# A change to a kernel

A Trainium2 kernel in raw Bass. Each change is traced through the code before it is run; then its result is given, and at the end why.

## The inputs

From the reference program:

~~~python
D_MODEL = 1024
BATCH = 1
SEQ = 256
DEPTH = 2
N_EVEN = (DEPTH + 1) // 2
N_ODD = DEPTH // 2
CONV_WIDTH = 4
NORM_EPS = 1e-6
LRU_WIDTH = D_MODEL
LRU_BLOCKS = 16
LRU_BLOCK = LRU_WIDTH // LRU_BLOCKS
LRU_C = 8.0
SSD_WIDTH = D_MODEL
SSD_HEAD_DIM = 64
SSD_HEADS = SSD_WIDTH // SSD_HEAD_DIM
SSD_GROUPS = 2
SSD_STATE = 128
SSD_CHUNK = 128
SSD_CONV_CH = SSD_WIDTH + 2 * SSD_GROUPS * SSD_STATE
REC_IN = 2 * LRU_WIDTH + SSD_WIDTH + SSD_CONV_CH + SSD_HEADS
REC_OUT = LRU_WIDTH + SSD_WIDTH
ATT_HEADS = 16
ATT_HEAD_DIM = D_MODEL // ATT_HEADS
ATT_WIDTH = ATT_HEADS * ATT_HEAD_DIM
ROPE_DIM = ATT_HEAD_DIM // 4
ROPE_THETA = 500000.0
DILATED_PATTERNS = ((128, 1), (512, 4), (2048, 16))
FFN_HIDDEN = -(-8 * D_MODEL // (3 * 256)) * 256
CHUNK = 64
Q_BLOCK = 128
MLA_HEADS = 8
MLA_Q_LORA = 512
MLA_KV_LORA = 256
MLA_NOPE = 128
MLA_ROPE = 64
MLA_V = 128
MLA_WIDTH = MLA_HEADS * MLA_V
ROPE_BASE = 10000.0
RWKV_HEAD = 64
RWKV_HEADS = D_MODEL // RWKV_HEAD
GLA_HEADS = 4
def setup_inputs(seed=0):
    out = dict(first_inputs(seed))
    for name, value in second_inputs(seed + 1).items():
        if name != "x":
            out[name + "_2"] = value
    return out
def setup_inputs(seed=0):
    import zlib
    import numpy as np
    out = dict(_drawn_inputs(seed))
    spreads = {}
    factors = {'lru_b_r': 8.0,
     'lru_b_i': 8.0,
     'att_norm': 3.026,
     'att_q_norm': 5.515,
     'att_k_norm': 5.918,
     'norm_post_2': 3.047,
     'rwkv_k_a_2': 4.559,
     'rwkv_r_k_2': 4.173}
    for name, (base, spread) in spreads.items():
        noise = np.random.default_rng([zlib.crc32(name.encode()), seed]).standard_normal(out[name].shape)
        drawn = base * np.exp(spread * noise) if base else spread * noise
        out[name] = jnp.asarray(drawn.astype(out[name].dtype))
    for name, factor in factors.items():
        out[name] = (out[name] * factor).astype(out[name].dtype)
    return out
~~~

## The kernel

This version passes the check below. Parts that the changes do not touch are left out, as marked.

~~~python
from contextlib import ExitStack
import numpy as np
import concourse.bass as bass
from concourse import mybir
F32 = mybir.dt.float32
F32R = mybir.dt.float32r
I32 = mybir.dt.int32
ALU = mybir.AluOpType
ACT = mybir.ActivationFunctionType
AX = mybir.AxisListType.X
P = 128
T = 256
TT = T // P
D = 1024
DK = D // P
# ... lines 16 to 19 left out
CH = 64
CAUSAL = P + T
# ... lines 22 to 48 left out
    chunks = np.where(k // CH <= q // CH, 0.0, 1e30)
# ... lines 50 to 70 left out
    at, n = {}, 0
    for name, a in parts.items():
        at[name] = (n, n + a.shape[1])
# ... lines 74 to 85 left out
    at, pack, row = {}, 0, 0
# ... lines 87 to 89 left out
        at[name] = (pack, row, n)
# ... lines 91 to 103 left out
        self.sem, self.counts = sem, {}
    def due(self, eng, n=1):
        k = self.counts[id(eng)] = self.counts.get(id(eng), 0) + n
        return k
# ... lines 108 to 117 left out
def program(nc, A, out, stop=None):
    with ExitStack() as ctx:
        def sem(name):
            return Count(ctx.enter_context(nc.semaphore(name)))
        def flat(x):
            return x.rearrange("p a b -> p (a b)")
# ... lines 124 to 131 left out
        X_SHIFT, H_SHIFT, HIDDEN_SHIFT = (16, 16), (16, 16), (48, 48)
# ... lines 133 to 136 left out
        def buf(*shape):
            n = int(np.prod(shape))
            at = place[0]
            place[0] += n
            assert place[0] <= AR, ("the arena is too small", place[0])
            v = common[:, at:at + n] if at < COMMON else arena[:, at - COMMON:at - COMMON + n]
            if len(shape) == 2:
                v = v.rearrange("p (a b) -> p a b", a=shape[0])
            if len(shape) == 3:
                v = v.rearrange("p (a b c) -> p a b c", a=shape[0], b=shape[1])
            return v
# ... lines 148 to 154 left out
        def rounded(*shape, at=None):
            n = int(np.prod(shape))
            if at is None:
                at = aligned()
                place[0] += n
            assert COMMON <= at and at + n <= AR, ("the arena is too small", at)
            views_made[0] += 1
            with ExitStack() as room:
                if at > COMMON:
                    room.enter_context(nc.sbuf_tensor(f"below_{views_made[0]}", [P, at - COMMON], F32))
                v = room.enter_context(nc.sbuf_tensor(f"rounded_{views_made[0]}", [P, n], F32R))
            return shaped(v[:, :], shape)
# ... lines 167 to 177 left out
        def const(name):
            return cst[:, CONST_AT[name][0]:CONST_AT[name][1]]
        ident, ones, ones64, half, tri = (const(n) for n in ("ident", "ones", "ones64", "half", "tri"))
        cols = buf(PACKS * P)
        def col(name, i=0, n=1):
            name, _, l = name.partition("/")
            pack, row, rows = VEC_AT[name]
            at = pack * P + row + i + (int(l) * (rows // 2) if l else 0)
            return cols[:, at:at + n]
# ... lines 187 to 246 left out
        MX, SM = [buf(TT) for _ in range(2)], [buf(TT) for _ in range(4)]
# ... lines 248 to 256 left out
        lent = place[0]
# ... lines 258 to 260 left out
        UNIT_RAW, UNIT_LOW = zip(*[in_place(UNIT) for _ in range(RAWS)])
        assert place[0] == base + WHOLE
        M, M_LOW = in_place(DK, T)
        GT = buf(DK, T)
        XOUT = flat(M).rearrange("p (t d) -> p t d", t=TT)
        GPRE, GPOST = ([m[:, n * 8:n * 8 + 8] for m in MODS] for n in (1, 2))
        WL, GL = buf(T + 1), buf(T)
# ... lines 268 to 272 left out
        QN, KN, ZM, OM, SQM = (buf(DK, T) for _ in range(5))
        ROTM = OM[:, 0:4]
        VM = buf(TT, D)
        at_scores = place[0]
        MSC, MPR, MPT = ([buf(CAUSAL) for _ in range(n)] for n in (2, 3, 2))
        MMX, MSM = [buf(TT) for _ in range(2)], [buf(TT) for _ in range(3)]
# ... lines 279 to 295 left out
        OG_HIGH = rounded(DK, T)
        place[0] = second_base
        raw = [buf(DK, T + 1) for _ in range(3)]
        R_LOW = rounded(DK, T, at=aligned() + DK * T)
        KQ, KR_, BDF = buf(2, DK, T), buf(DK, T), buf(DK, T)
        KKDD, R = KQ[:, 0], KQ[:, 1]
        AA, SW, CC = BDF, KKDD, raw[2][:, :, 1:]
# ... lines 303 to 310 stand in the diff
        ST = [buf(DK, CH) for _ in range(2 * TT)]
        at_products = place[0]
# ... lines 313 to 315 left out
        place[0] = max(after_products, after_preparation)
        AN = [None, buf(16, CH)]
        ECEND = buf(DK, 4)
        KAI, KEPT = buf(8), buf(24)
        assert place[0] <= AR
        place[0] = after_preparation
        R_HIGH = rounded(DK, T)
# ... lines 323 to 337 left out
        KKD, V_, BONUS = (x[:, :, 0:T] for x in raw)
        KFACTOR = flat(W2).rearrange("p (a b) -> p a b", a=DK)
# ... lines 340 to 348 left out
        taken = [sem("half_taken_a"), sem("half_taken_b")]
# ... lines 350 to 354 left out
        vector_step, scalar_step = sem("vector_step_done"), sem("scalar_step_done")
# ... lines 356 to 377 left out
        decays = sem("decays")
        fronts_zeroed = sem("fronts_zeroed")
# ... lines 380 to 385 left out
        head_rms = sem("head_rms")
        head_squares = sem("head_squares")
        heads_out = sem("heads_out")
# ... lines 389 to 398 left out
        lora_gates = sem("lora_gates")
        lora_mixed = sem("lora_mixed")
        lora_ready = sem("lora_ready")
# ... lines 402 to 419 left out
        rms_ready = sem("rms_ready")
        rows_landed = sem("rows_landed")
# ... lines 422 to 427 stand in the diff
        act_squares, squares_added = sem("act_squares"), sem("squares_added")
        ssd_conv_done = sem("ssd_conv_done")
# ... lines 430 to 487 left out
        def halves(s, job):
            return (job.at + job.n + 1 - s) // 2
# ... lines 490 to 500 left out
            def through(self, more=0):
                return self.first + self.units - 1 + more
# ... lines 503 to 522 left out
        def multiply_units(job, units=None, pieces=None, after=None):
            units = list(range(job.units) if units is None else units)
            if pieces:
                first_units_by_pieces(job, *pieces)
                units = units[2:]
            for i in units:
                multiply_unit(job, i)
                if after:
                    after(i)
# ... lines 532 to 592 left out
        def high_act(through):
            while high_by_act[0] and high_by_act[0][0] <= through:
                high_parts(act, lambda to, frm: act.activation(to, frm, ACT.Copy), high_by_act[0].pop(0), unit_high_s)
        def split_v(through):
            while split_left[0] and split_left[0][0] <= through:
                u = split_left[0].pop(0)
                done = unit_high if job_of[u].high == "vector" else unit_high_s
                if done is unit_high:
                    high_parts(dve, dve.tensor_copy, u, unit_high)
                dve.wait_ge(done.sem, done.due(dve))
                raw = raw_view(job_of[u], u, UNIT_RAW)
                dve.tensor_tensor(raw_view(job_of[u], u, UNIT_LOW), raw, high_view(job_of[u], u).bitcast(F32), ALU.subtract)\
                   .then_inc(unit_low.sem, 1)
        def take_units(eng, job, step, before=None, only=None):
            for i in range(job.n) if only is None else only:
                if before:
                    before(i)
                s = (job.at + i) % 2
                eng.wait_ge(unit_used.sem, job.done(i))
                step(i, psum[s].rearrange("p (a b) -> p a b", a=2), taken[s].sem, (job.at + i) // 2)
        def high_before(job, more):
            return lambda i: high_act(job.done(i) - 1 + more)
        def split_before(job, more):
            return lambda i: split_v(job.done(i) - 1 + more)
# ... lines 617 to 622 left out
        def two(dst, i, lo=0, n=T):
            if isinstance(i, int):
                return dst[:, 2 * i:2 * i + 2, lo:lo + n]
            return dst[:, bass.ds(i * 2, 2), lo:lo + n]
# ... lines 627 to 630 left out
        def keep(dst, func, lo=0):
            return lambda i, bank, done, rounds: act.activation(two(dst, i, lo), bank, func).then_inc(done, 1)
        def keep_tokens(dst):
            return lambda i, bank, done, rounds: act.activation(tokens(dst, i), bank, ACT.Copy).then_inc(done, 1)
        def add_to_x(i, bank, done, rounds):
            dve.tensor_tensor(two(X, i), bank, two(X, i), ALU.add).then_inc(done, 1)
# ... lines 637 to 763 left out
        def softplus_v(x, a, b, c, dst, meanwhile=None):
# ... lines 765 to 834 left out
        def second_jobs(l):
# ... lines 836 to 838 left out
            ukv = A["mla_w_ukv_2"][l].rearrange("(k p) (h c) -> p k h c", p=P, c=256)
# ... lines 840 to 842 left out
            def proj(name, n, high=None, at=0):
                return Stream(n, 2 * n, HX if high else H, columns(w, IN_AT[name] + at * COLS), high=high)
            def merge(name, rhs, high=None):
                return Stream(4, 8, rhs, columns(A[name][l], 0), high=high)
# ... lines 847 to 852 left out
            def head_loads(v, kt, heads, lo, c):
                return lambda i, slot: [(slot[:, k, :].rearrange("p (h c) -> p h c", h=heads),
                                         v[:, k, i * heads:(i + 1) * heads, lo:lo + c]) for k in range(kt)]
            QX, KX = (CQ_HIGH, CQ_LOW), (CKV_HIGH, CKV_LOW)
            return {
                "cq": proj("cq", 2, "vector"), "ckv": proj("ckv", 1, "vector"),
# ... lines 859 to 861 left out
                "mz": proj("mz", 4, "vector"), "ga": proj("ga", 4, "vector"),
                "uqn": Stream(4, 4, QX, head_loads(uq, 4, 2, 0, 128), kt=4, width=COLS, high="vector", per=4),
# ... lines 864 to 871 stand in the diff
                "ro": merge("rwkv_w_o_2", (R_HIGH, R_LOW), "scalar"),
                "gv": Stream(4, 8, HX, gv_loads, kt=4, width=COLS, high="vector", by_token=True),
                "gz": proj("gz", 4, "vector"), "gc": proj("gc", 4, "scalar"),
                "go": merge("gla_w_o_2", (OG_HIGH, OG_LOW), "scalar"),
                "out": merge("w_out_2", (M_HIGH, M_LOW), "scalar"),
            }
        second = [second_jobs(l) for l in range(2)]
        at = 0
# ... lines 880 to 883 left out
        at, job_of = 0, []
# ... lines 885 to 893 left out
        def native_pieces_pe(job, ks, ready):
            s, rounds = job.at % 2, job.at // 2
            for k in ks:
                if k == 0:
                    for i in range(2):
                        pe.wait_ge(unit_landed[(job.first + i) % RAWS].sem, landed_units(job.first + i))
                    pe.wait_ge(taken[s].sem, rounds)
                pe.wait_ge(ready.sem, ready.due(pe))
                for i in range(2):
                    last = pe.matmul(psum[s][:, i * T:i * T + T], raw_view(job, job.first + i, UNIT_RAW)[:, k, :], job.rhs[:, k, :],
                                     start=(i, k) == (0, 0), stop=k == job.kt - 1, skip_group_check=True)
                    if k == job.kt - 1:
                        last.then_inc(unit_used.sem, 1)
        def attend_pe(heads, score, value, turned, taken, meanwhile):
            for i in range(heads + 4):
# ... lines 909 to 912 left out
                if 3 <= i < heads + 3:
# ... lines 914 to 916 left out
                if i >= 4:
                    pe.wait_ge(probs_turned.sem, probs_turned.due(pe))
                    bank, free, done = taken.fill()
                    pe.wait_ge(free.sem, free.due(pe))
                    pt = turned[1][(i - 4) % 2]
# ... lines 922 to 928 stand in the diff
                    dve.wait_ge(full.sem, full.due(dve))
                    dve.scalar_tensor_tensor(sc[i % 2], bank[:, 0:CAUSAL], -scale, mask, ALU.mult, ALU.add)\
                       .then_inc(free.sem, 1)
                    dve.wait_ge(free.sem, free.due(dve))
                    for t in range(TT):
                        sig = scores_ready if t else vector_step
                        dve.tensor_reduce(mx[i % 2][:, t:t + 1], sc[i % 2][:, ROWS[t]], axis=AX, op=ALU.min)\
                           .then_inc(sig.sem, 1)
                        dve.wait_ge(sig.sem, sig.due(dve))
                if 1 <= i <= heads:
                    dve.wait_ge(probs_ready.sem, probs_ready.due(dve))
                    sums = sm[(i - 1) % 3]
                    dve.reciprocal(sums, sums)\
                       .then_inc(sums_inverted.sem, 1)
                    dve.wait_ge(sums_inverted.sem, sums_inverted.due(dve))
                if i >= 4 and take:
# ... lines 945 to 950 stand in the diff
                for t in range(TT):
                    scaled_rows = pr[i % 3][:, ROWS[t]]
                    gp.tensor_scalar(scaled_rows, scaled_rows, sm[i % 3][:, t:t + 1], None, ALU.mult)\
                      .then_inc(probs_scaled.sem, 1)
        def attend_act(heads, sc, pr, pt, mx, sm, meanwhile):
            for i in range(heads + 4):
                if 3 <= i < heads + 3:
# ... lines 958 to 963 left out
                if i < heads:
                    act.wait_ge(scores_ready.sem, scores_ready.due(act))
                    n = i % 2
                    for t in range(TT):
                        sig = probs_ready if t else scalar_step
                        act.activation(pr[i % 3][:, ROWS[t]], sc[n][:, ROWS[t]], ACT.Exp, bias=mx[n][:, t:t + 1],
                            scale=-1.0, accum_out=sm[i % 3][:, t:t + 1])\
# ... lines 971 to 974 left out
        def pair_scores_of_heads_pe(p):
            pair = [vbanks.fill() for _ in range(2)]
# ... lines 977 to 1016 left out
        def attend_pairs_v():
# ... lines 1018 to 1033 left out
            def take(p):
# ... lines 1035 to 1039 left out
                dve.nop().then_inc(heads_out.sem, 1)
# ... lines 1041 to 1057 left out
        def attend_pairs_act():
            def exponentials(h):
                act.wait_ge(scores_ready.sem, scores_ready.due(act))
                for t in range(TT):
                    sig = probs_ready if t else scalar_step
                    act.activation(PR[h % 4][:, ROWS[t]], SC[h % 2][:, ROWS[t]], ACT.Exp, bias=MX[h % 2][:, t:t + 1],
                        scale=-1.0, accum_out=SM[h % 4][:, t:t + 1])\
# ... lines 1065 to 1305 left out
        def mla_pe(j, l):
# ... lines 1307 to 1314 left out
            pe.matmul(bank[:, 0:T], const("mla_rot"), KR[:, 0, :], start=True, stop=True).then_inc(done, 1)
# ... lines 1316 to 1323 left out
            for k in range(0, 4, 2):
                bank, free, done = vbanks.fill()
                pe.wait_ge(free.sem, free.due(pe))
                pe.matmul(bank, const("mla_rot"), flat(QR[:, k:k + 2, :]), start=True, stop=True).then_inc(done, 1)
# ... lines 1328 to 1331 left out
            def score(h, bank):
                for t in range(TT):
                    here = slice(t * P, t * P + P)
# ... lines 1335 to 1337 left out
            def meanwhile(i):
                if i == 1:
                    multiply_units(j["ukv"], range(1, 2))
                if i == 3:
                    for s in range(2):
                        pe.wait_ge(taken[s].sem, (j["ukv"].at + 2 + 1 - s) // 2)
# ... lines 1344 to 1356 stand in the diff
                pe.wait_ge(free.sem, free.due(pe))
            return [bank for bank, _, _ in pair], [done for _, _, done in pair]
        feat = [slice(e * CH, e * CH + CH) for e in range(2)]
        def tile_of(x, t):
            return x[:, :, t * P:t * P + P]
        def lower_scores_pe(t):
            kkd, bd = tile_of(KKDD, t), tile_of(BDF, t)
# ... lines 1364 to 1559 left out
        def lora_pair_pe(k):
            bank, done = fill_both(abanks)
            for n in range(2):
                for e in range(2):
                    last = pe.matmul(bank[e][:, n * T:n * T + T], flat(W2)[feat[e], (k + n) * P:(k + n) * P + P], WL[feat[e], 1:], start=True, stop=True)
                    if n:
# ... lines 1566 to 1582 stand in the diff
            multiply_units(j["gb0"])
            pe.wait_ge(tile_operands.sem, tile_operands.due(pe))
            chunk_tiles_pe(j)
# ... lines 1586 to 1866 left out
        def ssd_decays_v(t, through=None):
# ... lines 1868 to 2091 left out
        def scaled_halves_v(job, dst, more, only):
            def step(i, bank, done, rounds):
                dve.tensor_tensor(two(dst, i), bank, over(STAT[:, 0, :], 2, T), ALU.mult).then_inc(done, 1)
            take_units(dve, job, step, split_before(job, more), only)
            for s in range(2):
                dve.wait_ge(taken[s].sem, (job.at + only[-1] + 2 - s) // 2)
        def norm_heads_v(x, gain):
            dve.wait_ge(head_rms.sem, head_rms.due(dve))
# ... lines 2100 to 2185 left out
        def merge_v(job, tmp, more, after=None):
            def step(i, bank, done, rounds):
# ... lines 2188 to 2191 left out
                dve.tensor_tensor(two(M, i), two(M, i), tile, ALU.add).then_inc(merged.sem, 1)
# ... lines 2193 to 2196 left out
        def mix_lora_v(j, l):
            dve.wait_ge(taken[0].sem, halves(0, j["gl"]))
            dve.wait_ge(taken[1].sem, halves(1, j["gl"]))
            before = SQR[:, 0, :]
            dve.tensor_tensor(before, WL[:, 0:T], WL[:, 1:T + 1], ALU.subtract)\
               .then_inc(vector_step.sem, 1)
            dve.wait_ge(vector_step.sem, vector_step.due(dve))
            dve.scalar_tensor_tensor(before, before, col(f"rwkv_mu_2/{l}", 24), WL[:, 1:T + 1], ALU.mult, ALU.add)\
               .then_inc(vector_step.sem, 1)
            dve.wait_ge(vector_step.sem, vector_step.due(dve))
            dve.tensor_copy(WL[:, 1:T + 1], before)\
               .then_inc(lora_mixed.sem, 1)
            dve.wait_ge(lora_mixed.sem, lora_mixed.due(dve))
        def mla_v(j, l):
            n2 = lambda n: f"{n}_2/{l}"
# ... lines 2212 to 2233 left out
            for x, nt in ((KR, 1), (QR, 4)):
# ... lines 2235 to 2255 left out
                if x is KR:
# ... lines 2257 to 2261 left out
            dve.wait_ge(taken[1].sem, halves(1, j["mz"]))
            def take(h, bank, free):
                dve.tensor_tensor(OM[:, h, :], bank, ZM[:, h, :], ALU.mult)\
# ... lines 2265 to 2276 stand in the diff
            dve.wait_ge(sig.sem, sig.due(dve))
        KAPPA = float(np.exp(np.float64(-0.5)))
        def keep_v(dst, bank, free):
# ... lines 2280 to 2283 left out
        def level_v(t, n, half):
            for e in range(2):
                bank, full, free = vbanks.empty()
                dve.wait_ge(full.sem, full.due(dve))
                dve.copy_predicated(IU[t][:, half * 4:half * 4 + 4, e, 0, :], over(const(f"level{n}"), 4, CH).bitcast(I32),
# ... lines 2289 to 2297 left out
        def first_level_v(t, half):
            for e in range(2):
                bank, full, free = vbanks.empty()
                dve.wait_ge(full.sem, full.due(dve))
                mask = const("level0_upto").rearrange("p (x c) -> p x c", x=2).unsqueeze(1).to_broadcast([P, 4, 2, CH]).bitcast(I32)
# ... lines 2303 to 2312 left out
        def later_scores_v(t, half):
            for e in range(2):
                bank, full, free = vbanks.empty()
                dve.wait_ge(full.sem, full.due(dve))
                mask = const("before_upto").rearrange("p (x c) -> p x c", x=2).unsqueeze(1).to_broadcast([P, 4, 2, CH])
# ... lines 2318 to 2333 left out
        def first_inverse_values_v():
            early, late = slice(0, CH), slice(CH, P)
            pair = [vbanks.empty() for _ in range(2)]
# ... lines 2337 to 2353 left out
        def state_values_v(c):
            rows = slice(c * CH, c * CH + CH)
            for e in range(2):
                bank, full, free = vbanks.empty()
                dve.wait_ge(full.sem, full.due(dve))
                heads = slice(e * DK, e * DK + DK)
# ... lines 2360 to 2375 left out
        def tile_out_v(t):
            pair = [vbanks.empty() for _ in range(2)]
# ... lines 2378 to 2398 left out
        def norm_rows_v():
            dve.wait_ge(head_rms.sem, head_rms.due(dve))
# ... lines 2401 to 2424 left out
        def chunk_tiles_v(j):
# ... lines 2426 to 2439 left out
            dve.tensor_tensor(HX[1], H, HX[0].bitcast(F32), ALU.subtract)\
# ... lines 2441 to 2445 left out
            state_values_v(1)
            split_v(j["gq"].first)
# ... lines 2448 to 2500 stand in the diff
                dve.tensor_scalar(flat(SQR[:, k:k + 2, :]), bank, 1e-24, None, ALU.max)\
# ... lines 2502 to 2507 stand in the diff
            add_before_v(R, raw[1], receptance_mixed)
            split_v(j["v"].first + 3)
            dve.tensor_tensor(RK, R, KR_, ALU.mult)\
               .then_inc(vector_step.sem, 1)
            dve.wait_ge(vector_step.sem, vector_step.due(dve))
            split_v(j["v"].first + 4)
            dve.tensor_tensor(RK, RK, along(col(n2("rwkv_r_k"), 0, 8), DK, T), ALU.mult)\
# ... lines 2515 to 2552 stand in the diff
            dve.wait_ge(vector_step.sem, vector_step.due(dve))
            dve.memset(flat(ST[0]), 0.0)\
# ... lines 2555 to 2588 left out
        def gate_in_v(j, l):
            n2 = lambda n: f"{n}_2/{l}"
# ... lines 2591 to 2616 left out
        def gla_v(j, l):
            n2 = lambda n: f"{n}_2/{l}"
# ... lines 2619 to 2698 left out
        def layer_scales_v(l):
            n2 = lambda n: f"{n}_2/{l}"
# ... lines 2701 to 2772 left out
        def take_in_act():
            logarithms_act()
            act.dma_start(cst[:, 0:FIRST_CONST], A["const"][:, 0:FIRST_CONST]).then_inc(first_constants.sem, 16)
# ... lines 2776 to 2778 left out
        def load_rows_and_constants():
# ... lines 2780 to 2786 left out
            sp.dma_start(cst[:, FIRST_CONST:], A["const"][:, FIRST_CONST:]).then_inc(later_constants.sem, 16)
# ... lines 2788 to 2807 left out
        def keep_and_tap(raw, dst, w, b, half=0):
            def step(i, bank, done, rounds):
                i += half
                act.activation(two(raw, i, 3), bank, ACT.Copy).then_inc(done, 1)
# ... lines 2812 to 2946 left out
        def head_scales_act(through=None):
# ... lines 2948 to 2955 left out
            act.activation(flat(RS), flat(RS), ACT.Exp, scale=-0.5)\
               .then_inc(head_rms.sem, 1)
            act.wait_ge(head_rms.sem, head_rms.due(act))
# ... lines 2959 to 3001 left out
        def mla_act(j, l):
# ... lines 3003 to 3020 left out
            take_units(act, j["ga"], keep(GT, ACT.Sigmoid), high_before(j["ga"], 2))
            take_units(act, j["uqn"], keep(QN, ACT.Copy), high_before(j["uqn"], 2))
            take_units(act, j["uqr"], keep(QR, ACT.Copy), high_before(j["uqr"], 2))
            take_units(act, j["ukn"], keep(KN, ACT.Copy), high_before(j["ukn"], 2))
# ... lines 3025 to 3042 stand in the diff
                for gate, name, (bank, full, free) in zip((SW, AA), ("rwkv_w0", "rwkv_a0"), pair):
                    act.wait_ge(full.sem, full.due(act))
                    for n in range(2):
                        last = act.activation(gate[:, k + n, :], bank[:, n * T:n * T + T], ACT.Sigmoid, bias=col(n2(name), k + n))
                    last.then_inc(free.sem, 1)
                    act.wait_ge(free.sem, free.due(act))
                act.nop().then_inc(lora_gates.sem, 1)
            def keep_shares(ahead, here, mu):
                def step(i, bank, done, rounds):
                    for n in (2 * i, 2 * i + 1):
                        act.activation(ahead[:, n, 1:], bank[:, n % 2, :], ACT.Copy, scale=col(n2("rwkv_mu"), mu + n))
                        last = act.activation(here[:, n, :], bank[:, n % 2, :], ACT.Copy, scale=KEPT[:, mu + n:mu + n + 1])
# ... lines 3055 to 3074 stand in the diff
            act.activation(E1, CC, ACT.Exp, scale=-KAPPA)\
               .then_inc(scalar_step.sem, 1)
# ... lines 3077 to 3106 stand in the diff
            take_units(act, j["v"], keep_v_, only=range(2, 3))
            for k in range(0, DK, 2):
# ... lines 3109 to 3114 left out
            high_act(j["gb0"].first + 1)
            take_units(act, j["v"], keep_v_, only=range(3, 4))
            high_act(j["gb0"].first + 2)
            act.wait_ge(taken[0].sem, halves(0, j["mo"]))
            act.wait_ge(taken[1].sem, halves(1, j["mo"]))
# ... lines 3120 to 3192 left out
            act.activation(ROW_RSTD, ROW_RSTD, ACT.Exp, scale=-0.5)\
               .then_inc(head_rms.sem, 1)
            act.wait_ge(head_rms.sem, head_rms.due(act))
# ... lines 3196 to 3204 left out
        def gla_act(j, l):
# ... lines 3206 to 3232 left out
            act.activation(EL, flat(GC).rearrange("p (c t) -> p c t", t=CH)[:, :, CH - 1], ACT.Exp,
                scale=1.0 / 16)\
# ... lines 3235 to 3284 left out
        def _(_a):
# ... lines 3286 to 3293 left out
            for l in range(2):
# ... lines 3295 to 3305 left out
                def square_and_scale(i, bank, done, rounds):
                    act.activation(two(SQM, i), bank, ACT.Square).then_inc(act_squares.sem, 1)
# ... lines 3308 to 3405 left out
~~~

## The check

Each version is built for the chip and then run in the instruction-level simulator with its race detector on. The run must end, and the outputs must be finite and agree with the reference within bounds. A version can fail by a data race, a semaphore race, a deadlock, NaN or inf, wrong values, a read of memory that it has not written, or a refusal by the build. The simulator fills memory that was never written with NaN and refuses most reads of bytes that still belong to an earlier tile.

## Change 1, to the kernel above

~~~diff
--- before.py
+++ after.py
@@ -303,8 +303,11 @@
         tile_base = place[0]
         heads_of = lambda x: x.rearrange("p (h c) -> p h c", h=16)
         W2 = buf(16, P)
-        E1, E2, SQR = buf(DK, T), buf(DK, T), buf(DK, T)
+        SQR, E2, E1 = buf(DK, T), buf(DK, T), buf(DK, T)
         after_preparation = place[0]
+        om_at = after_preparation - DK * T
+        om_at += (lent + X_SHIFT[0] - om_at) % 64
+        OM_HIGH, OM_LOW = (rounded(DK, T, at=om_at + n * DK * T) for n in range(2))
         place[0] = tile_base
         INV_UB = [buf(2, 16, CH) for _ in range(TT)]
         KV_UV = [buf(2, 16, CH), flat(raw[0])[:, 0:2 * 16 * CH].rearrange("p (x h c) -> p x h c", x=2, h=16)]
@@ -422,6 +425,7 @@
         scores_ready = sem("scores_ready")
         rows_out, rows_squared, rows_summed = sem("rows_out"), sem("rows_squared"), sem("rows_summed")
         receptance_mixed = sem("receptance_mixed")
+        heads_high, heads_split = sem("heads_high"), sem("heads_split")
         rows_normed, rows_turned = sem("rows_normed"), sem("rows_turned")
         second_begins = sem("second_begins")
         squares_ready = sem("squares_ready")
@@ -864,8 +868,7 @@
                 "uqr": Stream(2, 2, QX, head_loads(uq, 4, 4, 128, 64), kt=4, width=COLS, high="vector", per=4),
                 "ukn": Stream(4, 2, KX, head_loads(ukv, 2, 4, 0, 128), kt=2, width=2 * COLS, high="vector", per=2),
                 "ukv": Stream(4, 2, KX, head_loads(ukv, 2, 4, 128, 128), kt=2, width=2 * COLS, high="vector", per=2, by_token=True),
-                "mo": merge("mla_w_o_2", OM),
-                "k": proj("k", 4, "scalar"), "r": proj("r", 4, "scalar"), "v": proj("v", 4, "scalar"),
+                "k": proj("k", 4, "scalar"), "mo": merge("mla_w_o_2", (OM_HIGH, OM_LOW), "scalar"), "r": proj("r", 4, "scalar"), "v": proj("v", 4, "scalar"),
                 "gb0": proj("gb", 2, "scalar"), "gb1": proj("gb", 1, at=2), "gb2": proj("gb", 1, at=3),
                 "rz0": proj("rz", 2), "rz1": proj("rz", 1, "scalar", at=2), "rz2": proj("rz", 1, "scalar", at=3),
                 "gq": proj("gq", 2, "scalar"), "gk": proj("gk", 2, "scalar"),
@@ -922,7 +925,7 @@
                     pe.matmul(bank[:, 0:T], value(i - 4, 0), pt[:, 0:T], start=True, stop=False)
                     pe.matmul(bank[:, P:T], value(i - 4, 1), pt[:, T:CAUSAL], start=False, stop=True).then_inc(done, 1)
                 meanwhile(i)
-        def attend_v(heads, scale, mask, sc, mx, sm, take):
+        def attend_v(heads, scale, mask, sc, mx, sm, take, meanwhile):
             for i in range(heads + 4):
                 if i < heads:
                     bank, full, free = vbanks.empty()
@@ -945,6 +948,7 @@
                     bank, full, free = vbanks.empty()
                     dve.wait_ge(full.sem, full.due(dve))
                     take(i - 4, bank[:, 0:T], free)
+                meanwhile(i)
         def attend_g(heads, pr, sm):
             for i in range(heads):
                 gp.wait_ge(sums_inverted.sem, sums_inverted.due(gp))
@@ -1344,13 +1348,9 @@
                 if i == 7:
                     pe.wait_ge(taken[0].sem, halves(0, j["ukv"]))
                     pe.wait_ge(taken[1].sem, halves(1, j["ukv"]))
-                if i == 9:
-                    native_pieces_pe(j["mo"], range(4), heads_out)
-                if i == 10:
-                    native_pieces_pe(j["mo"], range(4, 6), heads_out)
+                if i in (9, 10):
+                    multiply_units(j["k"], range(i - 9, i - 8))
             attend_pe(8, score, lambda h, s: VM[:, s, h * P:h * P + P], (MPR, MPT), vbanks, meanwhile)
-            native_pieces_pe(j["mo"], range(6, 8), heads_out)
-            multiply_units(j["mo"], range(2, 8))
         def fill_both(banks):
             pair = [banks.fill() for _ in range(2)]
             for _, free, _ in pair:
@@ -1566,17 +1566,19 @@
                         last.then_inc(done[e], 1)
         def rwkv_pe(j):
             pe.wait_ge(layer_raw.sem, layer_raw.due(pe, DK))
-            multiply_units(j["k"], range(1))
+            multiply_units(j["k"], range(2, 5))
             pe.wait_ge(lora_ready.sem, lora_ready.due(pe))
             pe.wait_ge(lora_weights.sem, lora_weights.due(pe, 32))
             lora_pair_pe(0)
-            for i in range(1, 4):
+            for i in range(5, 8):
                 multiply_units(j["k"], range(i, i + 1))
-                lora_pair_pe(2 * i)
-            multiply_units(j["k"], range(4, 8))
-            multiply_units(j["r"], range(6))
+                lora_pair_pe(2 * i - 8)
+            pe.wait_ge(heads_out.sem, heads_out.due(pe, 8))
+            pe.wait_ge(heads_split.sem, heads_split.due(pe, 2))
+            multiply_units(j["mo"])
+            multiply_units(j["r"], range(2))
             head_sums_pe(SQR, DK, vbanks)
-            multiply_units(j["r"], range(6, 8))
+            multiply_units(j["r"], range(2, 8))
             multiply_units(j["v"], range(6))
             head_sums_pe(RK, DK, abanks)
             multiply_units(j["v"], range(6, 8))
@@ -2265,12 +2267,37 @@
                    .then_inc(free.sem, 1)
                 dve.wait_ge(free.sem, free.due(dve))
                 dve.nop().then_inc(heads_out.sem, 1)
-            attend_v(8, 192 ** -0.5, const("chunks"), MSC, MMX, MSM, take)
-            mix_lora_v(j, l)
-            dve.wait_ge(taken[0].sem, halves(0, j["ga"]))
-            dve.wait_ge(taken[1].sem, halves(1, j["ga"]))
+            def meanwhile(i):
+                if i == 8:
+                    begin_delta_v(l)
+                    split_v(j["k"].first)
+                if i == 9:
+                    split_v(j["k"].first + 1)
+                if i == 10:
+                    split_v(j["k"].first + 2)
+                    low_heads_v(slice(0, 6))
+            attend_v(8, 192 ** -0.5, const("chunks"), MSC, MMX, MSM, take, meanwhile)
+            split_v(j["k"].first + 3)
+            low_heads_v(slice(6, 8))
+        def low_heads_v(heads):
+            dve.wait_ge(heads_high.sem, heads_high.due(dve))
+            dve.tensor_tensor(OM_LOW[:, heads, :], OM[:, heads, :], OM_HIGH[:, heads, :].bitcast(F32), ALU.subtract)\
+               .then_inc(heads_split.sem, 1)
+        def begin_delta_v(l):
+            dve.tensor_scalar(KEPT, col(f"rwkv_mu_2/{l}", 0, 24), -1.0, 1.0, ALU.mult, ALU.add)\
+               .then_inc(vector_step.sem, 1)
+            dve.wait_ge(vector_step.sem, vector_step.due(dve))
+            dve.tensor_scalar(KAI, col(f"rwkv_k_a_2/{l}", 0, 8), -1.0, 1.0, ALU.mult, ALU.add)\
+               .then_inc(vector_step.sem, 1)
+            dve.wait_ge(vector_step.sem, vector_step.due(dve))
+            for x in raw:
+                sig = fronts_zeroed if x is raw[2] else vector_step
+                dve.memset(x[:, :, 0:1], 0.0)\
+                   .then_inc(sig.sem, 1)
+                dve.wait_ge(sig.sem, sig.due(dve))
+        def gate_heads_v(j, only):
             take_units(dve, j["mo"], lambda i, bank, done, rounds:
-                  dve.tensor_tensor(two(M, i), bank, two(GT, i), ALU.mult).then_inc(done, 1), split_before(j["mo"], 2))
+                  dve.tensor_tensor(two(M, i), bank, two(GT, i), ALU.mult).then_inc(done, 1), None, only)
         def add_before_v(dst, src, sig):
             dve.tensor_tensor(dst, dst, src[:, :, 0:T], ALU.add)\
                .then_inc(sig.sem, 1)
@@ -2448,53 +2475,50 @@
             tile_out_v(1)
         def rwkv_v(j, l):
             n2 = lambda n: f"{n}_2/{l}"
-            dve.wait_ge(taken[0].sem, halves(0, j["mo"]))
-            dve.wait_ge(taken[1].sem, halves(1, j["mo"]))
-            dve.tensor_scalar(KEPT, col(n2("rwkv_mu"), 0, 24), -1.0, 1.0, ALU.mult, ALU.add)\
-               .then_inc(vector_step.sem, 1)
-            dve.wait_ge(vector_step.sem, vector_step.due(dve))
-            for x in raw:
-                sig = fronts_zeroed if x is raw[2] else vector_step
-                dve.memset(x[:, :, 0:1], 0.0)\
-                   .then_inc(sig.sem, 1)
-                dve.wait_ge(sig.sem, sig.due(dve))
-            dve.tensor_scalar(KAI, col(n2("rwkv_k_a"), 0, 8), -1.0, 1.0, ALU.mult, ALU.add)\
-               .then_inc(vector_step.sem, 1)
-            dve.wait_ge(vector_step.sem, vector_step.due(dve))
-            split_v(j["k"].first + 3)
-            for i in range(4):
-                split_v(j["k"].first + 4 + i)
+            def scans(pair):
                 dve.wait_ge(lora_gates.sem, lora_gates.due(dve))
-                for k in (2 * i, 2 * i + 1):
+                for k in (2 * pair, 2 * pair + 1):
                     dve.tensor_tensor_scan(CC[:, k, :], const("run"), SW[:, k, :], 0.0, ALU.mult, ALU.add)\
                        .then_inc(vector_step.sem, 1)
                     dve.wait_ge(vector_step.sem, vector_step.due(dve))
+            split_v(j["k"].first + 4)
+            mix_lora_v(j, l)
+            split_v(j["k"].first + 6)
+            scans(0)
+            split_v(j["k"].through())
+            scans(1)
+            split_v(j["mo"].first)
+            scans(2)
+            split_v(j["mo"].first + 2)
+            dve.wait_ge(taken[0].sem, halves(0, j["k"]))
+            dve.wait_ge(taken[1].sem, halves(1, j["k"]))
+            add_before_v(KR_, raw[0], vector_step)
+            scans(3)
+            split_v(j["mo"].first + 3)
             dve.tensor_tensor(SW, CC, SW, ALU.subtract)\
                .then_inc(cumulated.sem, 1)
             dve.wait_ge(cumulated.sem, cumulated.due(dve))
-            split_v(j["r"].first)
-            for k in range(DK):
-                dve.tensor_scalar(KFACTOR[:, k, :], AA[:, k, :], col(n2("rwkv_k_a"), k), KAI[:, k:k + 1], ALU.mult, ALU.add)\
-                   .then_inc(vector_step.sem, 1)
-                kfactors = vector_step.due(dve)
-            split_v(j["r"].first + 2)
-            dve.wait_ge(taken[0].sem, halves(0, j["k"]))
-            dve.wait_ge(taken[1].sem, halves(1, j["k"]))
-            add_before_v(KR_, raw[0], vector_step)
-            split_v(j["r"].first + 3)
+            dve.wait_ge(taken[0].sem, halves(0, j["ga"]))
+            dve.wait_ge(taken[1].sem, halves(1, j["ga"]))
+            gate_heads_v(j, range(1))
+            split_v(j["mo"].first + 5)
             dve.tensor_tensor(KKD, KR_, along(col(n2("rwkv_k_k"), 0, 8), DK, T), ALU.mult)\
                .then_inc(vector_step.sem, 1)
             dve.wait_ge(vector_step.sem, vector_step.due(dve))
-            split_v(j["r"].first + 4)
+            gate_heads_v(j, range(1, 2))
+            split_v(j["mo"].through())
             dve.tensor_tensor(SQR, KKD, KKD, ALU.mult)\
                .then_inc(head_squares.sem, 1)
             dve.wait_ge(head_squares.sem, head_squares.due(dve))
-            split_v(j["r"].first + 6)
-            dve.wait_ge(vector_step.sem, kfactors)
+            gate_heads_v(j, range(2, 3))
+            split_v(j["r"].first)
+            dve.wait_ge(lora_gates.sem, lora_gates.due(dve))
             dve.tensor_tensor(KR_, KR_, KFACTOR, ALU.mult)\
                .then_inc(vector_step.sem, 1)
             dve.wait_ge(vector_step.sem, vector_step.due(dve))
-            split_v(j["r"].through())
+            split_v(j["r"].first + 1)
+            gate_heads_v(j, range(3, 4))
+            split_v(j["r"].first + 3)
             for k in range(0, DK, 2):
                 bank, full, free = vbanks.empty()
                 dve.wait_ge(full.sem, full.due(dve))
@@ -2502,6 +2526,20 @@
                    .then_inc(free.sem, 1)
                 dve.wait_ge(free.sem, free.due(dve))
             dve.nop().then_inc(guarded_squares.sem, 1)
+            split_v(j["r"].first + 5)
+            dve.wait_ge(head_rms.sem, head_rms.due(dve))
+            dve.tensor_tensor(KKD, KKD, SQR, ALU.mult)\
+               .then_inc(vector_step.sem, 1)
+            dve.wait_ge(vector_step.sem, vector_step.due(dve))
+            split_v(j["r"].first + 6)
+            dve.tensor_tensor(BDF, KKD, AA, ALU.mult)\
+               .then_inc(vector_step.sem, 1)
+            dve.wait_ge(vector_step.sem, vector_step.due(dve))
+            split_v(j["v"].first + 1)
+            dve.wait_ge(decays.sem, decays.due(dve))
+            dve.scalar_tensor_tensor(KKDD, KKD, -1.0, SW, ALU.mult, ALU.mult)\
+               .then_inc(vector_step.sem, 1)
+            dve.wait_ge(vector_step.sem, vector_step.due(dve))
             split_v(j["v"].first + 2)
             dve.wait_ge(taken[0].sem, halves(0, j["r"]))
             dve.wait_ge(taken[1].sem, halves(1, j["r"]))
@@ -2515,38 +2553,25 @@
                .then_inc(head_squares.sem, 1)
             dve.wait_ge(head_squares.sem, head_squares.due(dve))
             split_v(j["v"].first + 5)
-            dve.wait_ge(head_rms.sem, head_rms.due(dve))
-            dve.tensor_tensor(KKD, KKD, SQR, ALU.mult)\
+            dve.tensor_tensor(BDF, BDF, E2, ALU.mult)\
                .then_inc(vector_step.sem, 1)
             dve.wait_ge(vector_step.sem, vector_step.due(dve))
             split_v(j["v"].first + 6)
-            dve.tensor_tensor(BDF, KKD, AA, ALU.mult)\
+            dve.tensor_tensor(R, R, E1, ALU.mult)\
                .then_inc(vector_step.sem, 1)
             dve.wait_ge(vector_step.sem, vector_step.due(dve))
             split_v(j["v"].through())
-            dve.wait_ge(decays.sem, decays.due(dve))
-            dve.tensor_tensor(R, R, E1, ALU.mult)\
-               .then_inc(vector_step.sem, 1)
-            dve.wait_ge(vector_step.sem, vector_step.due(dve))
-            split_v(j["gb0"].first)
-            dve.scalar_tensor_tensor(KKDD, KKD, -1.0, SW, ALU.mult, ALU.mult)\
-               .then_inc(vector_step.sem, 1)
-            dve.wait_ge(vector_step.sem, vector_step.due(dve))
-            split_v(j["gb0"].first + 1)
-            dve.tensor_tensor(BDF, BDF, E2, ALU.mult)\
+            dve.tensor_tensor(KR_, KR_, E2, ALU.mult)\
+               .then_inc(vector_step.sem, 1)
+            dve.wait_ge(vector_step.sem, vector_step.due(dve))
+            dve.tensor_copy(ECEND, E1.rearrange("p k (c t) -> p k c t", t=CH)[:, :, :, CH - 1])\
                .then_inc(vector_step.sem, 1)
             dve.wait_ge(vector_step.sem, vector_step.due(dve))
             split_v(j["gb0"].first + 2)
-            dve.tensor_tensor(KR_, KR_, E2, ALU.mult)\
-               .then_inc(vector_step.sem, 1)
-            dve.wait_ge(vector_step.sem, vector_step.due(dve))
-            split_v(j["gb0"].through())
-            dve.tensor_copy(ECEND, E1.rearrange("p k (c t) -> p k c t", t=CH)[:, :, :, CH - 1])\
-               .then_inc(vector_step.sem, 1)
-            dve.wait_ge(vector_step.sem, vector_step.due(dve))
             dve.wait_ge(taken[0].sem, halves(0, j["v"]))
             dve.wait_ge(taken[1].sem, halves(1, j["v"]))
             add_before_v(V_, raw[2], vector_step)
+            split_v(j["gb0"].through())
             dve.wait_ge(bonus_sums.sem, bonus_sums.due(dve, 4))
             dve.tensor_tensor(BONUS, RK, V_, ALU.mult)\
                .then_inc(vector_step.sem, 1)
@@ -3025,18 +3050,22 @@
             take_units(act, j["ukv"], keep_tokens(VM), high_before(j["ukv"], 2), only=range(2))
             def meanwhile(i):
                 if i == 2:
-                    take_units(act, j["ukv"], keep_tokens(VM), high_before(j["ukv"], 2), only=range(2, 4))
+                    take_units(act, j["ukv"], keep_tokens(VM), high_before(j["ukv"], 0), only=range(2, 4))
+                if 8 <= i <= 10:
+                    high_act(j["k"].first + i - 8)
+                if i == 10:
+                    high_heads_act(slice(0, 6), 6 if l else DK + 6)
+            def high_heads_act(heads, n):
+                act.wait_ge(heads_out.sem, heads_out.due(act, n))
+                act.activation(OM_HIGH[:, heads, :], OM[:, heads, :], ACT.Copy)\
+                   .then_inc(heads_high.sem, 1)
             attend_act(8, MSC, MPR, MPT, MMX, MSM, meanwhile)
+            high_act(j["k"].first + 4)
+            high_heads_act(slice(6, 8), 2)
         def rwkv_act(j, l):
             n2 = lambda n: f"{n}_2/{l}"
-            act.wait_ge(taken[j["mo"].at % 2].sem, j["mo"].at // 2 + 1)
             act.dma_start(flat(W2)[0:64, 0:D], A["rwkv_w2_2"][l]).then_inc(lora_weights.sem, 16)
             act.dma_start(flat(W2)[64:128, 0:D], A["rwkv_a2_2"][l]).then_inc(lora_weights.sem, 16)
-            act.wait_ge(lora_mixed.sem, lora_mixed.due(act))
-            act.activation(WL[0:64, 1:], WL[0:64, 1:], ACT.Tanh)\
-               .then_inc(lora_ready.sem, 1)
-            act.wait_ge(lora_ready.sem, lora_ready.due(act))
-            high_act(j["k"].first + 2)
             act.wait_ge(fronts_zeroed.sem, fronts_zeroed.due(act))
             def lora_pair_act(k):
                 pair = [abanks.empty() for _ in range(2)]
@@ -3055,20 +3084,34 @@
                     last.then_inc(done, 1)
                 return step
             keep_k, keep_r, keep_v_ = keep_shares(raw[0], KR_, 8), keep_shares(raw[1], R, 0), keep_shares(raw[2], V_, 16)
-            high_act(j["k"].first + 3)
+            high_act(j["k"].first + 5)
+            take_units(act, j["k"], keep_k, only=range(1))
+            act.wait_ge(heads_split.sem, heads_split.due(act, 2))
+            take_units(act, j["k"], keep_k, only=range(1, 2))
+            act.wait_ge(lora_mixed.sem, lora_mixed.due(act))
+            act.activation(WL[0:64, 1:], WL[0:64, 1:], ACT.Tanh)\
+               .then_inc(lora_ready.sem, 1)
+            act.wait_ge(lora_ready.sem, lora_ready.due(act))
+            high_act(j["k"].first + 6)
             lora_pair_act(0)
-            high_act(j["k"].first + 4)
-            take_units(act, j["k"], keep_k, only=range(1))
+            high_act(j["k"].through())
             lora_pair_act(2)
-            high_act(j["k"].first + 5)
+            take_units(act, j["k"], keep_k, only=range(2, 3))
+            high_act(j["mo"].first)
             lora_pair_act(4)
-            high_act(j["k"].first + 6)
-            take_units(act, j["k"], keep_k, only=range(1, 2))
+            high_act(j["mo"].first + 2)
+            take_units(act, j["k"], keep_k, only=range(3, 4))
             lora_pair_act(6)
-            high_act(j["k"].through())
-            take_units(act, j["k"], keep_k, only=range(2, 3))
-            high_act(j["r"].first + 2)
-            take_units(act, j["k"], keep_k, only=range(3, 4))
+            def key_factors_act(ks):
+                for k in ks:
+                    act.activation(KFACTOR[:, k, :], AA[:, k, :], ACT.Identity, bias=KAI[:, k:k + 1], scale=col(n2("rwkv_k_a"), k))\
+                       .then_inc(scalar_step.sem, 1)
+                act.wait_ge(scalar_step.sem, scalar_step.due(act, len(ks)))
+            high_act(j["mo"].first + 3)
+            key_factors_act(range(4))
+            high_act(j["mo"].first + 4)
+            key_factors_act(range(4, 8))
+            act.nop().then_inc(lora_gates.sem, 1)
             high_act(j["r"].first + 3)
             logarithms_act()
             act.wait_ge(cumulated.sem, cumulated.due(act))
@@ -3077,30 +3120,30 @@
             act.wait_ge(scalar_step.sem, scalar_step.due(act))
             high_act(j["r"].first + 4)
             take_units(act, j["r"], keep_r, only=range(1))
-            high_act(j["r"].first + 6)
-            act.activation(E2, CC, ACT.Exp, scale=KAPPA)\
-               .then_inc(scalar_step.sem, 1)
-            act.wait_ge(scalar_step.sem, scalar_step.due(act))
-            take_units(act, j["r"], keep_r, only=range(1, 2))
-            high_act(j["r"].through())
-            take_units(act, j["r"], keep_r, only=range(2, 3))
-            high_act(j["v"].first + 1)
             act.wait_ge(guarded_squares.sem, guarded_squares.due(act))
             act.activation(flat(SQR), flat(SQR), ACT.Ln)\
                .then_inc(scalar_step.sem, 1)
             act.wait_ge(scalar_step.sem, scalar_step.due(act))
-            high_act(j["v"].first + 2)
-            take_units(act, j["r"], keep_r, only=range(3, 4))
-            high_act(j["v"].first + 3)
+            high_act(j["r"].first + 5)
             act.activation(flat(SQR), flat(SQR), ACT.Exp, scale=-0.5)\
                .then_inc(head_rms.sem, 1)
             act.wait_ge(head_rms.sem, head_rms.due(act))
+            high_act(j["r"].first + 6)
+            take_units(act, j["r"], keep_r, only=range(1, 2))
+            act.activation(E2, CC, ACT.Exp, scale=KAPPA)\
+               .then_inc(scalar_step.sem, 1)
+            act.wait_ge(scalar_step.sem, scalar_step.due(act))
+            high_act(j["r"].through())
+            take_units(act, j["r"], keep_r, only=range(2, 3))
+            high_act(j["v"].first + 1)
+            act.activation(flat(SW), flat(SW), ACT.Exp, scale=-KAPPA)\
+               .then_inc(decays.sem, 1)
+            act.wait_ge(decays.sem, decays.due(act))
+            high_act(j["v"].first + 2)
+            take_units(act, j["r"], keep_r, only=range(3, 4))
             high_act(j["v"].first + 4)
             act.wait_ge(receptance_mixed.sem, receptance_mixed.due(act))
             take_units(act, j["v"], keep_v_, only=range(1))
-            act.activation(flat(SW), flat(SW), ACT.Exp, scale=-KAPPA)\
-               .then_inc(decays.sem, 1)
-            act.wait_ge(decays.sem, decays.due(act))
             high_act(j["v"].first + 6)
             take_units(act, j["v"], keep_v_, only=range(1, 2))
             high_act(j["v"].through())
~~~

### Trace

1. Hunks in order.
 - Arena: E1 and SQR swap places; OM_HIGH and OM_LOW (`rounded(DK, T)`, 2048 floats each) are laid from near `after_preparation - DK*T`.
 - New semaphores `heads_high`, `heads_split`.
 - Job order becomes k, mo, r, v; mo takes the split pair.
 - `attend_v` gains `meanwhile`.
 - `mla_pe` multiplies k units 0 and 1 at i = 9, 10; `rwkv_pe` does k 2..7, mo, then r.
 - DVE: `begin_delta_v` (KEPT, KAI, raw fronts) and k splits move into attention; `low_heads_v`, `gate_heads_v`; `rwkv_v` is reordered.
 - ACT: `high_heads_act`, `key_factors_act`, `rwkv_act` reordered; the W2 load loses its wait on `taken`.

2. Sizes. From `tile_base`, W2 is 0..2048, SQR 2048..4096, E2 4096..6144, E1 6144..8192. `om_at` is 6144 plus 0 to 63, so OM_HIGH lies in E1 and at most 63 floats beyond; OM_LOW ends at most 63 + 2048 past `after_preparation`. R_HIGH is also 2048 floats from an aligned `after_preparation` and already fits. SQR and E2 stay below OM_HIGH, which lets SQR be written while mo is multiplied. The swap does that work.

3. Does E1's exponential overwrite OM_HIGH while PE reads it? ACT writes E1 after `high_act(j["r"].first + 3)` and `cumulated`. PE issues mo before r. The high part of r unit 3 needs a reused slot, so with up to four slots mo unit 7 has been used; the slot count and the wait in `high_parts` are left out. Nothing printed shows an overlap.

4. Who writes OM_HIGH and OM_LOW before the read? ACT copies heads 0..5 after `heads_out.due(act, n)`, n = 14 for l = 0 and 6 for l = 1, then two more. Each layer's attention posts 8, after `free` has been waited for. The first extra DK = 8 matches eight pair takes in the first program, as `take(p)` posts one each; that loop is partly left out. DVE waits `heads_high` 1 and then 2, and posts `heads_split` after each subtraction. PE waits `heads_out` 8 and `heads_split` 2 before `multiply_units(j["mo"])`. PE formerly consumed 4 + 2 + 2 = 8 `heads_out` per layer, so its count is unchanged. Closed.

5. SW and AA are written by ACT over second-half memory that may hold OM. ACT waits `heads_split` by 2 before `lora_pair_act(0)`, so both reads of OM by DVE have completed; PE now reads only the split pair.

6. W2 load. The removed wait proved attention over. Directly before `rwkv_act`, `high_heads_act(slice(6, 8), 2)` waits for head 7's output, which follows the last value matmul. That replaces it. `key_factors_act` overwrites W2 after `lora_pair_act(6)`, whose `full` waits follow the last LoRA matmul. Closed.

7. Fronts of `raw` are zeroed at i = 8, after take(4), while heads 5 to 7 still read ZM. Does raw[2] overlie ZM? raw[2] begins 2 * 2056 = 4112 past `second_base`, its fronts 4112 + 257k, the last at 5911. ZM starts two 2048 buffers after QN. If QN began at `second_base`, fronts 5397, 5654 and 5911 would fall in ZM heads 5, 6 and 7; if QN began 536 or more floats later, none would. The lines before QN, and the one that sets `second_base`, are left out. QN and KN are no longer needed: all eight scores have been consumed by i = 7. This remains the open risk.

8. KEPT and KAI are written at i = 8 and lie past `max(after_products, after_preparation)` by 1024 + 32 floats. OM_LOW reaches at most 2111 past `after_preparation`. `at_products` equals 4096 + 2048 + 2048 = 8192, the same as `after_preparation`, so the products must occupy about 1055 floats or more; their lines are left out. No overlap can be established. ACT reads both only after `fronts_zeroed`, which DVE posts after those writes were waited for.

9. Deadlock by hand, with two slots assumed. ACT highs k0 by i = 8, DVE splits k0 at i = 8, PE uses it at i = 9; the same for k1 and k2 a trip later. PE k4 needs k item 0 taken: ACT takes it after high k5, which needs only k3 used. DVE splits k4, then mixes the LoRA; ACT tanh releases PE's LoRA pair. DVE `split_v(k.first + 6)` meets ACT's high k6, issued before pair 0. DVE scans(0) meets pair 0. k7's split follows, and PE k7 comes before pair 6. The middle closes.

10. mo units 4, 5 need item 0 taken by `gate_heads_v(j, range(1))`, issued after scans(3), for which ACT's pair 6 depends on mo0 only. Units 6, 7 follow gate 1; r0, r1 follow gate 2, r2 follows gate 3. ACT's long `high_act(r.first + 3)` comes after the fifth `lora_gates` increment, so DVE's `lora_gates` wait before `KR_ * KFACTOR` does not depend on it. DVE `split_v(r.first + 3)` needs r1 used, which precedes `head_sums_pe(SQR)`. ACT's guarded wait is met before DVE needs high r5. No cycle.

11. Later data waits. E1 and E2 complete before `decays`, which DVE waits for before using either. BDF overwrites AA after the `lora_gates` wait that follows the key factors. KKDD overwrites SW in place after `decays`. The removed wait on mo's `taken` covered the M writes for the later merges; DVE's wait for `halves(s, j["r"])` requires higher counts on the same semaphores, hence covers mo.

12. Operand rules. ACT Identity with [P,1] scale and bias is affine, as the Trainium skill's ScalarE page says: `func(scale * in + bias)`. OM_HIGH and OM_LOW are F32R tensors written by ACT and DVE in SBUF, read by PE. `layer_raw` is now waited for after k0 and k1; its producers are left out, while HX already fed the cq and ckv jobs.

13. Weighing. No printed line shows a missing producer, a lost count or a cycle. The riskiest new access is the OM_HIGH/OM_LOW read by mo, closed by `heads_split.due(pe, 2)`. The raw-front memset against ZM, finite wrong values if it strikes, and KEPT against OM_LOW depend on unseen placement. The forecast is that the version passes, with those placements as its doubt.

Verdict before the run: it passes the check (chance of passing: 64 in 100).

### Result

The version passed the check. It also gave the right result on a Trainium2 chip.

## Why change 1 passed

A near version deadlocked:

~~~text
DeadlockException: Deadlock detected!
simulate(): machine quiescent with 44 timeline(s) still parked — deadlock:
  core 0 I-17621: parked on SemWait { wait: SyncWait { sync_type: semaphore, id: 217, ant_name: Some("heads_high"), wait_mode: sem_ge_imm, wait_value: Some(3), wait_reg: None }, receive_overhead_ns: 7 }
  core 0 I-20653: parked on SemWait { wait: SyncWait { sync_type: semaphore, id: 178, ant_name: Some("heads_out"), wait_mode: sem_ge_imm, wait_value: Some(30), wait_reg: None }, receive_overhead_ns: 8 }
[cut]
~~~

From that version to this one:

~~~diff
--- before.py
+++ after.py
@@ -3055,5 +3055,5 @@
                     high_act(j["k"].first + i - 8)
                 if i == 10:
-                    high_heads_act(slice(0, 6), 8 + 6)
+                    high_heads_act(slice(0, 6), 6 if l else DK + 6)
             def high_heads_act(heads, n):
                 act.wait_ge(heads_out.sem, heads_out.due(act, n))
~~~

It holds most narrowly at the count on `heads_out`. `due(act, n)` adds to a running target per engine, so each call must bring the target at least to the post of the last head it reads, and never beyond what DVE can post without it. DVE posts 8 per second-half attention, by `dve.nop().then_inc(heads_out.sem, 1)` in `take`; the first program's pair attention posts likewise, evidently 8 in all, once, before l = 0.

The line `high_heads_act(slice(0, 6), 6 if l else DK + 6)`, with the later call `high_heads_act(slice(6, 8), 2)`, gives ACT the targets 14, 16, 22 and 24: the 8 old posts plus six heads, two more, then 6 and 2 in layer 1.

The near version asked `8 + 6` in both layers: 14, 16, then 30. Its message shows that wait, `heads_out` at 30, against at most 24 posts by this count; 14 + 2 + 14 = 30 is ACT's third target there. The other parked wait, `heads_high` at 3, is likely DVE's first `low_heads_v` of layer 1, two per layer: DVE waits for the copy that ACT cannot start. The rule is the code's `Count.due`; the message confirms it.

After that, `pe.wait_ge(heads_split.sem, heads_split.due(pe, 2))` holds `mo` until both splits are done.

The trace in hindsight. The forecast was right. Step 4 decided it: n = 14 then 6, with 8 posts per attention and 8 from the first program. One false step, 10: "depends on mo0 only". Before pair 6 ACT also runs `take_units(act, j["k"], keep_k, only=range(3, 4))`, which needs the last k units. Step 9 is also wrong on k2: its high part and split come at i = 10, but PE multiplies only k0 and k1 in attention (`if i in (9, 10)`) and takes k2 first in `rwkv_pe`; no cycle follows from it. Step 9 assumed two slots and step 3 up to four; that number is left out. Steps 7 and 8 left placement open, and step 5 guessed where OM lies; step 4 rested on a partly left-out loop. The pass settles that the check finds no fault in the raw fronts over ZM or KAI and KEPT beside OM_LOW, and the near run supports the 8 earlier posts; the right chip result fits this.

To carry over. When a new wait uses a running per-engine count on a semaphore with earlier posts, add up posts and targets for every layer, since old posts must be absorbed once, not each time.
